# A change to a kernel

A Trainium2 kernel in Tile. Each change is traced through the code before it is run; then its result is given, and at the end why.

## The inputs

From the reference program:

~~~python
D_MODEL = 1024
BATCH = 1
SEQ = 1024
DEPTH = 1
CTX_LEN = 256
GRID_W = 64
EPS = 1e-6
HG_HEADS = 4
HG_DK = 128
HG_DV = 128
HG_KEY_WIDTH = HG_HEADS * HG_DK
HG_WIDTH = HG_HEADS * HG_DV
HG_CHUNK = 16
CM_CHUNK = 128
CM_GROUPS = 4
CM_WIDTH = 512
CM_GROUP_DIM = CM_WIDTH // CM_GROUPS
ROWS_PER_CHUNK = CM_CHUNK // GRID_W
SPLIT_IDX = (HG_KEY_WIDTH, 2 * HG_KEY_WIDTH, 3 * HG_KEY_WIDTH, 3 * HG_KEY_WIDTH + HG_WIDTH,
             3 * HG_KEY_WIDTH + 2 * HG_WIDTH, 3 * HG_KEY_WIDTH + 2 * HG_WIDTH + 2 * CM_WIDTH)
D_IN = 3 * HG_KEY_WIDTH + 2 * HG_WIDTH + 2 * CM_WIDTH + 2 * D_MODEL
N_EXPERTS = 64
TOP_K = 8
N_EXPERT_GROUPS = 8
TOPK_GROUPS = 4
D_EXPERT = 256
D_SHARED = 256
ROUTED_SCALE = 2.5
MOE_BLOCK = 256
kernel_name = 'hybrid_hgrn2_chunkmlp_moe_prefix_dit'
_drawn_inputs = setup_inputs
def setup_inputs(seed: int = 0) -> dict:
    key = jax.random.key(seed)
    ks = jax.random.split(key, 26)
    def nrm(k, shape, scale):
        return jax.random.normal(k, shape, jnp.float32) * scale
    def gain(k, shape):
        return 1.0 + nrm(k, shape, 0.05)
    D = D_MODEL
    return {
        'x': nrm(ks[0], (BATCH, SEQ, D), 1.0),
        'c': nrm(ks[1], (BATCH, D), 1.0),
        'ctx': nrm(ks[2], (BATCH, CTX_LEN, D), 1.0),
        'c_ctx': nrm(ks[3], (D,), 1.0),
        'w_ada': nrm(ks[4], (DEPTH, D, 6 * D), 0.5 * D ** -0.5),
        'b_ada': nrm(ks[5], (DEPTH, 6 * D), 0.02),
        'g_pre_mix': gain(ks[6], (DEPTH, D)),
        'g_post_mix': gain(ks[7], (DEPTH, D)),
        'g_pre_ffn': gain(ks[8], (DEPTH, D)),
        'g_post_ffn': gain(ks[9], (DEPTH, D)),
        'w_in': nrm(ks[10], (DEPTH, D, D_IN), D ** -0.5),
        'lb_logits': nrm(ks[11], (2, DEPTH + 1, HG_KEY_WIDTH), 0.1),
        'g_hgrn_out': gain(ks[12], (DEPTH, HG_DV)),
        'cm_ln_g': gain(ks[13], (DEPTH, CM_WIDTH)),
        'cm_ln_b': nrm(ks[14], (DEPTH, CM_WIDTH), 0.02),
        'w_spatial': nrm(ks[15], (DEPTH, CM_GROUPS, CM_CHUNK, CM_CHUNK), CM_CHUNK ** -0.5),
        'b_spatial': 1.0 + nrm(ks[16], (DEPTH, CM_CHUNK, CM_GROUPS), 0.1),
        'w_branch_a': nrm(ks[17], (DEPTH, HG_WIDTH, D), HG_WIDTH ** -0.5),
        'w_branch_b': nrm(ks[18], (DEPTH, CM_WIDTH, D), CM_WIDTH ** -0.5),
        'w_out': nrm(ks[19], (DEPTH, D, D), D ** -0.5),
        'w_router': nrm(ks[20], (DEPTH, D, N_EXPERTS), D ** -0.5),
        'b_router': nrm(ks[21], (DEPTH, N_EXPERTS), 0.01),
        'w_expert_gu': nrm(ks[22], (DEPTH, N_EXPERTS, D, 2 * D_EXPERT), D ** -0.5),
        'w_expert_down': nrm(ks[23], (DEPTH, N_EXPERTS, D_EXPERT, D), D_EXPERT ** -0.5),
        'w_shared_gu': nrm(ks[24], (DEPTH, D, 2 * D_SHARED), D ** -0.5),
        'w_shared_down': nrm(ks[25], (DEPTH, D_SHARED, D), D_SHARED ** -0.5),
    }
def setup_inputs(seed=0):
    import zlib
    import numpy as np
    out = dict(_drawn_inputs(seed))
    spreads = {}
    factors = {'ctx': 8.0, 'c_ctx': 8.0, 'g_post_ffn': 3.779, 'lb_logits': 6.965, 'cm_ln_b': 4.69}
    for name, (base, spread) in spreads.items():
        noise = np.random.default_rng([zlib.crc32(name.encode()), seed]).standard_normal(out[name].shape)
        drawn = base * np.exp(spread * noise) if base else spread * noise
        out[name] = jnp.asarray(drawn.astype(out[name].dtype))
    for name, factor in factors.items():
        out[name] = (out[name] * factor).astype(out[name].dtype)
    return out
~~~

## The kernel

This version passes the check below. Parts that the changes do not touch are left out, as marked.

~~~python
from contextlib import ExitStack
import concourse.bass as bass
import concourse.tile as tile
from concourse import mybir
from concourse.bass import ds
from concourse.masks import make_identity
from concourse._compat import with_exitstack
F32 = mybir.dt.float32
F32R = mybir.dt.float32r
F16 = mybir.dt.float16
BF16 = mybir.dt.bfloat16
I32 = mybir.dt.int32
AF = mybir.ActivationFunctionType
OP = mybir.AluOpType
AX = mybir.AxisListType
PSUM = bass.MemoryType.PSUM
DRAM = bass.MemoryType.DRAM
P = 128
D = 1024
T = 1024
L = 256
NH = 4
KB = D // P
EPS = 1e-6
NE = 64
STEPS = (64, 64, 64, 63, 60, 53, 46, 39, 33, 28, 19, 15, 12, 10, 7, 7, 3, 3, 3, 2, 2, 1, 1, 1)
# ... lines 27 to 38 stand in the diff
    def dump(name, ap, idx=None):
        if dbg and name in dbg:
            d = dbg[name]
            SP.dma_start(d if idx is None else d[idx], ap)
    cp = ctx.enter_context(tc.tile_pool(name="const", bufs=1))
    wp = ctx.enter_context(tc.tile_pool(name="pass", bufs=1))
    ph1 = ExitStack()
    c1 = ph1.enter_context(tc.tile_pool(name="const1", bufs=1))
    ident = cp.tile([P, P], F32, name="ident")
    make_identity(nc, ident)
    ones = cp.tile([P, P], F32, name="ones")
    V.memset(ones, 1.0)
    smask = c1.tile([P, 512], F32, name="smask")
    V.memset(smask, 1.0)
    V.memset(smask[:, 0:512:16], 0.0)
    smask8 = c1.tile([P, 32], F32, name="smask8")
    V.memset(smask8, 1.0)
    V.memset(smask8[:, 0:32:8], 0.0)
    triF = c1.tile([P, P], I32, name="triF")
    lowS = c1.tile([P, P], I32, name="lowS")
    eye32 = c1.tile([P, 32], I32, name="eye32")
# ... lines 60 to 63 left out
    st_ = wp.tile([P, 3 * P], F32, name="setup", tag="y", bufs=2)
    if True:
        G.iota(pI[:, 0:1], [[0, 1]], base=0, channel_multiplier=1)
        G.iota(colI, [[1, P]], base=0, channel_multiplier=0)
# ... lines 68 to 74 left out
        V.tensor_scalar(c16i, colI, 4, None, op0=OP.arith_shift_right)
# ... lines 76 to 78 left out
        V.tensor_tensor(ge, ge, c16, op=OP.mult)
# ... lines 80 to 82 left out
        V.tensor_scalar(eye32, colF[:, 0:32], pF[:, 2:3], None, op0=OP.is_equal)
    vt = c1.tile([P, 64], F32, name="vt")
    scl = c1.tile([P, KB, 2], F32, name="scl")
    A1 = c1.tile([P, KB, 2], F32, name="A1")
    B1 = c1.tile([P, KB, 2], F32, name="B1")
    lbp = c1.tile([P, 8], F32, name="lbp")
    lbm = c1.tile([P, 8], F32, name="lbm")
    gout = c1.tile([P, 1], F32, name="gout")
    def rsqrt(pool, ss, n, mul, nm):
        v = pool.tile([P, n], F32, name=f"rv{nm}", tag="rv", bufs=3)
        i = pool.tile([P, n], I32, name=f"ri{nm}", tag="ri", bufs=3)
        y = pool.tile([P, n], F32, name=f"ry{nm}", tag="ry", bufs=4)
        t = pool.tile([P, n], F32, name=f"rt{nm}", tag="rt", bufs=3)
        V.tensor_scalar(v, ss, mul, EPS, op0=OP.mult, op1=OP.add)
        V.tensor_scalar(i, v.bitcast(I32), 1, None, op0=OP.arith_shift_right)
        V.tensor_scalar(y.bitcast(I32), i, -1.0, float(0x5F3759DF), op0=OP.mult, op1=OP.add)
        for _ in range(3):
            V.tensor_tensor(t, y, y, op=OP.mult)
            V.scalar_tensor_tensor(t, t, -0.5, v, op0=OP.mult, op1=OP.mult)
            V.scalar_tensor_tensor(y, t, 1.5, y, op0=OP.add, op1=OP.mult)
        return y
    def split(h, l, src, heng="act"):
        if heng == "act":
            A.copy(h, src)
        else:
            V.tensor_copy(h, src)
        V.tensor_sub(l, src, h.bitcast(F32))
    def mm3(ps, terms):
        n = len(terms)
        for i, (ah, al, bh, bl) in enumerate(terms):
            TE.matmul(ps, ah, bh, start=(i == 0), stop=False)
            TE.matmul(ps, ah, bl, start=False, stop=False)
            last = TE.matmul(ps, al, bh, start=False, stop=(i == n - 1))
        return last
    pp = ph1.enter_context(tc.tile_pool(name="p1", bufs=1))
    psp = ph1.enter_context(tc.tile_pool(name="ps1", bufs=1, space=PSUM))
    NT2 = 39
    N4 = 2
    def t2(nm, shape=(P, 512), dt=F32):
        return pp.tile(list(shape), dt, name=nm, tag="t2", bufs=NT2)
    def er(nm, dt=F32):
        return wp.tile([P, 2, 512], dt, name=nm, tag="er", bufs=8)
    def pj(nm, n=512, dt=F32):
        return pp.tile([P, n], dt, name=nm, tag="pj", bufs=17)
    def sm(nm, n):
        return pp.tile([P, n], F32, name=nm, tag="sm", bufs=8)
    def pmm(nm, shape=(P, 512)):
        return psp.tile(list(shape), F32, name=nm, tag="mm", bufs=4)
    def ptr(nm, shape=(P, 512)):
# ... lines 132 to 155 stand in the diff
        for i in range(nt):
# ... lines 157 to 218 stand in the diff
            raw = pp.tile([P, 2, 512], F32, name=f"wr{nm}{kp}", tag="wr", bufs=3)
            SP.dma_start(raw, w_in[kp * 256:(kp + 1) * 256, col:col + 512].rearrange("(k p) f -> p k f", p=P))
            for j in range(2):
                h, l = al(f"w{nm}h{kp}{j}", dt=F32R), al(f"w{nm}l{kp}{j}", dt=F32R)
# ... lines 223 to 228 stand in the diff
        if si == 0:
            hs = [t[:, i] for t in (er(f"hh{sn}{k}", F32R) for k in range(KB // 2)) for i in range(2)]
            ls = [t[:, i] for t in (er(f"hl{sn}{k}", F32R) for k in range(KB // 2)) for i in range(2)]
        elif si == 1:
            hs = [t2(f"hh{sn}{k}", dt=F32R) for k in range(KB)]
            ls = [t2(f"hl{sn}{k}", dt=F32R) for k in range(KB)]
        else:
            hs2 = [t2(f"hh{sn}{k}", (P, 2, 256), F32R) for k in range(KB // 2)]
            ls2 = [t2(f"hl{sn}{k}", (P, 2, 256), F32R) for k in range(KB // 2)]
            hs = [hs2[k // 2][:, k % 2] for k in range(KB)]
# ... lines 239 to 285 stand in the diff
        h = pp.tile([P, nk, P], F32R, name=f"wh{nm}", tag="wh", bufs=2)
        l = wp.tile([P, nk, P], F32R, name=f"wl{nm}", tag="y", bufs=2)
        split(h, l, raw)
        return h, l
    def tokrows(w, si, i, nm):
        ps = pmm(f"ps{nm}")
        for k in range(KB):
            tokpart(ps, w, si, i, k)
        return ps
    def featrows(hw, si, nm):
        n = 512 if si < 2 else 256
# ... lines 297 to 317 stand in the diff
    V.tensor_tensor(lmv, lbv[:, :, 0, :], lbv[:, :, 1, :], op=OP.max)
    le = t2("le", (P, 2, 8))
    for b in range(2):
        V.tensor_tensor(le[:, b].rearrange("p (a k) -> p a k", a=2), lbv[:, :, b, :], lmv, op=OP.subtract)
    A.activation(le, le, AF.Exp)
    V.tensor_tensor(lm, le[:, 0], le[:, 1], op=OP.add)
    V.reciprocal(lm, lm)
    V.tensor_tensor(lbp, le[:, 0], lm, op=OP.mult)
    V.tensor_scalar(lbm, lbp, -1.0, 1.0, op0=OP.mult, op1=OP.add)
    def load_v(h):
        r = []
        for si in (0, 1):
            t = pp.tile([P, 4, P], F32, name=f"vh{h}{si}", tag="v", bufs=4)
            SP.dma_start(t, vsp[si * 512:si * 512 + 512, h * P:(h + 1) * P].rearrange("(b p) e -> p b e", p=P))
            r += [t[:, b] for b in range(4)]
        return r
    def proj(h):
        r = {}
        for nm, col in (("f0", C_FF), ("f1", C_FB), ("q", C_Q)):
            hw = narrow(w_in, col + h * P, f"{nm}{h}")
            for si in (0, 1):
                z = pj(f"{nm}{h}{si}")
                A.copy(z, featrows(hw, si, f"{nm}{h}{si}"))
                r[nm, si] = z
        return r
    def sigmoids(h, r):
        for si in (0, 1):
            for d in range(2):
                z = r[f"f{d}", si]
                m = pj(f"m{h}{d}{si}")
                A.activation(m, z, AF.Sigmoid, scale=-1.0)
                A.activation(z, z, AF.Sigmoid)
                r[f"f{d}", si] = (z, m)
        for si in (0, 1):
            e = t2(f"sq{h}{si}")
            last = A.activation(e, r["q", si], AF.Sigmoid)
            V.tensor_tensor(r["q", si], r["q", si], e, op=OP.mult)
        marks["sig"] = last.ins
    def bc16(ap):
        return ap
    def gates(hs, d, si, sp, sm, q):
        n = 512
        nsb, nch = n // P, n // 16
        nm = f"{hs[0]}{d}{si}"
        w = n // len(hs)
        sub = [(slice(i * w, i * w + w), slice(d * 4 + h, d * 4 + h + 1)) for i, h in enumerate(hs)]
        for cs, ix in sub:
            A.activation(sp[:, cs], sp[:, cs], AF.Ln, bias=lbp[:, ix], scale=lbm[:, ix])
# ... lines 366 to 371 left out
        last, mid = (15, 7) if d == 0 else (0, 8)
        c3 = ch(cc)
        Tl = c3[:, :, last]
        X = pp.tile([P, 4 * nch + nsb], F32, name=f"X{nm}", tag="X", bufs=8)
        In = pp.tile([P, nch], F32, name=f"In{nm}", tag="In", bufs=2)
        if d == 0:
            V.tensor_tensor_scan(In, smask8[:, 0:nch], Tl, 0.0, op0=OP.mult, op1=OP.add)
        else:
            V.tensor_tensor_scan(In[:, ::-1], smask8[:, 0:nch], c3[:, ::-1, last], 0.0, op0=OP.mult, op1=OP.add)
# ... lines 381 to 385 left out
        V.tensor_tensor(b8(FK), tot.unsqueeze(2).broadcast_to((P, nsb, 8)), In8, op=OP.subtract)
# ... lines 387 to 389 left out
        if need:
            V.tensor_tensor(FQ, In, Tl, op=OP.subtract)
            p3 = In8[:, :, 3 if d == 0 else 4].unsqueeze(2).broadcast_to((P, nsb, 4))
            kh = slice(0, 4) if d == 0 else slice(4, 8)
            qh = slice(4, 8) if d == 0 else slice(0, 4)
# ... lines 395 to 398 left out
            T4 = c3.rearrange("p (s c) j -> p s c j", c=4)[:, :, 1:3, last]
# ... lines 400 to 406 left out
        V.tensor_tensor(ch(e), bc(Tl), c3, op=OP.subtract)
        A.activation(e, e, AF.Exp)
        for cs, ix in sub:
            V.scalar_tensor_tensor(e[:, cs], sm[:, cs], lbm[:, ix], e[:, cs], op0=OP.mult, op1=OP.mult)
        ke = e
        r = dict(ke=ke, tot=Xt, FK=bc(FK), FQ=bc(FQ))
        if need:
# ... lines 414 to 416 left out
            A.activation(kd, dm, AF.Exp, scale=-1.0)
            A.activation(dm, dm, AF.Exp)
            marks["exp"] = A.activation(cc, cc, AF.Exp).ins
            V.scalar_tensor_tensor(kd, sm, lbm[:, sub[0][1]], kd, op0=OP.mult, op1=OP.mult)
# ... lines 421 to 440 left out
    def kTrans(h, d, si, g):
        nsb = 4
        pt = ptr(f"pk{h}{d}{si}")
        for s in range(nsb):
            TE.transpose(pt[:, s * P:(s + 1) * P], g["ke"][:, s * P:(s + 1) * P], ident)
        kt = t2(f"kt{h}{d}{si}", (P, nsb * P))
        A.copy(kt, pt[:, 0:nsb * P])
        return kt
    def scores(h, si, gf, gb):
        at = phg(f"at{h}{si}")
        dp = phg(f"dp{h}{si}", (P, 2, 4, 32))
        for s in range(4):
# ... lines 453 to 455 left out
            for g in (0, 64):
                a, b = o + g, o + g + 32
                TE.matmul(at[g:g + 32, b:b + 32], gf["w32"][:, a:a + 32], gf["w32"][:, b:b + 32], start=True, stop=True,
                          tile_position=(0, g))
                TE.matmul(at[g + 32:g + 64, a:a + 32], gb["w32"][:, b:b + 32], gb["w32"][:, a:a + 32], start=True,
                          stop=True, tile_position=(0, g + 32))
            for b in range(4):
                r, a = 32 * b, o + 32 * b
                TE.matmul(at[r:r + 32, a + 16:a + 32], gf["ke"][:, a:a + 32], gf["qe"][:, a + 16:a + 32], start=True,
                          stop=True, tile_position=(0, r))
                TE.matmul(at[r:r + 32, a:a + 16], gb["ke"][:, a:a + 32], gb["qe"][:, a:a + 16], start=True, stop=True,
                          tile_position=(0, r))
                TE.matmul(dp[r:r + 32, 0, s], gf["kd"][:, a:a + 32], gf["qd"][:, a:a + 32], start=True, stop=True,
                          tile_position=(0, r))
                TE.matmul(dp[r:r + 32, 1, s], gb["kd"][:, a:a + 32], gb["qd"][:, a:a + 32], start=True, stop=True,
                          tile_position=(0, r))
        at_s = t2(f"ats{h}{si}")
        A.copy(at_s, at)
        dg = t2(f"dg{h}{si}", (P, 2, 4, 32))
        G.memset(dg[:, 0], 0.0)
        e4 = eye32.unsqueeze(1).broadcast_to((P, 4, 32))
        V.copy_predicated(dg[:, 0], e4, dp[:, 1])
        V.tensor_tensor(dg[:, 0], dg[:, 0], dp[:, 0], op=OP.add)
        A.copy(dg[:, 1], dp[:, 1])
# ... lines 480 to 485 left out
    asp = dr.tile([512, T], F32, name="asp")
    def hgrn(h, pr):
        g, kt = {}, {}
        hs = slice(h * P, (h + 1) * P)
        vh = load_v(h)
        ats = []
        for si in range(2):
            for d in range(2):
                g[d, si] = gates([h], d, si, *pr[f"f{d}", si], pr["q", si])
            ats.append(scores(h, si, g[0, si], g[1, si]))
# ... lines 496 to 499 left out
        for d in range(2):
# ... lines 501 to 508 left out
            for (si, b), (so, bo) in zip(lat[:-1], lat[1:]):
                pu = ptr(f"pu{h}{d}{si}{b}", (P, P))
# ... lines 511 to 514 left out
        for si in range(2):
            po = phg(f"po{h}{si}")
            for b in range(4):
                bs = slice(b * P, (b + 1) * P)
# ... lines 519 to 521 left out
            on = t2(f"on{h}{si}")
            ss = pp.tile([P, 4], F32, name=f"hss{h}{si}", tag="hss", bufs=2)
            for b in range(4):
                bs = slice(b * P, (b + 1) * P)
                A.activation(on[:, bs], po[:, bs], AF.Square, accum_out=ss[:, b:b + 1])
            rs = rsqrt(pp, ss, 4, 1.0 / P, f"h{h}{si}")
            for b in range(4):
                bs = slice(b * P, (b + 1) * P)
                V.tensor_scalar(on[:, bs], po[:, bs], rs[:, b:b + 1], None, op0=OP.mult)
            pt = ptr(f"pa{h}{si}")
            for b in range(4):
                bs = slice(b * P, (b + 1) * P)
                TE.transpose(pt[:, bs], on[:, bs], ident)
            A.activation(on, pt, AF.Copy, scale=gout)
            marks["asp"] = SP.dma_start(asp[hs, si * 512:si * 512 + 512], on)
    s_ctx = {}
    zc = {}
    def context_proj():
        for d in range(2):
            for hp in range(2):
                z = pj(f"zc{d}{hp}")
                for j in range(2):
                    hw = narrow(w_in, (C_FF, C_FB)[d] + (hp * 2 + j) * P, f"c{d}{hp}{j}")
                    A.copy(z[:, j * 256:j * 256 + 256], featrows(hw, 2, f"c{d}{hp}{j}"))
                zc[d, hp] = z
    def context_sig():
        for k, z in zc.items():
            m = pj(f"mc{k[0]}{k[1]}")
            A.activation(m, z, AF.Sigmoid, scale=-1.0)
            A.activation(z, z, AF.Sigmoid)
            zc[k] = (z, m)
    def context():
        vc = []
        for b in range(2):
            t = t2(f"vc{b}")
            SP.dma_start(t, vsp[T + b * P:T + b * P + P, :])
            vc.append(t)
        for (d, hp), (z, m) in zc.items():
# ... lines 560 to 562 left out
            for j in range(2):
                h = hp * 2 + j
                st = pp.tile([P, P], F32, name=f"sx{h}{d}", tag="sx", bufs=8)
# ... lines 566 to 576 left out
    def spatial():
# ... lines 578 to 598 left out
        for si in range(2):
            for i in range(4):
                ps = tokrows(wv, si, i, f"cv{si}{i}")
# ... lines 602 to 607 left out
                rs = rsqrt(pp, ag[:, 1:2], 1, 1.0, f"l{si}{i}")
                V.tensor_scalar(va, va, ag[:, 0:1], rs, op0=OP.subtract, op1=OP.mult)
                vn.append(va)
        for g in range(4):
            hw = narrow(w_in, C_U + g * P, f"u{g}")
            for si in range(2):
# ... lines 614 to 620 left out
                ps = featrows(hw, si, f"u{g}{si}")
# ... lines 622 to 645 left out
        V.tensor_tensor(g_, g_, e, op=OP.mult)
        V.tensor_tensor(a, a, g_, op=OP.mult)
# ... lines 648 to 651 left out
    def branch_b():
        for j in range(KB):
            wg = narrow(w_in, C_GB + j * P, f"gb{j}")
            wb = narrow(wbb, j * P, f"bb{j}", 4)
            for si in range(2):
                ps = featrows(wg, si, f"gb{j}{si}")
# ... lines 658 to 666 left out
    def wo_part(k):
        raw = pp.tile([P, 2, 512], F32, name=f"wro{k}", tag="wr", bufs=3)
        SP.dma_start(raw, w_out[k * P:(k + 1) * P, :].rearrange("p (h f) -> p h f", h=2))
        hs = []
        for hf in range(2):
# ... lines 672 to 676 left out
    def branch_a():
        mk = marks["ysp", 7].ins
        for j in range(KB):
            wa = narrow(wba, j * P, f"ba{j}", 4)
# ... lines 681 to 701 left out
    def ada_rows(ms):
        for m in ms:
# ... lines 704 to 712 left out
            ps = ptr(f"pad{m}")
            TE.matmul(ps, ones, acc, start=True, stop=True)
            bb = pp.tile([P, 512], F32, name=f"bad{m}", tag="bb", bufs=1)
# ... lines 716 to 734 left out
    def choose(i, s_, r):
# ... lines 736 to 740 left out
        V.tensor_tensor(sel, s_, brb, op=OP.add)
        g3 = lambda a, n: a.rearrange("p (g j) -> p g j", j=n)
        s8 = g3(sel, 8)
        hi, lo = g3(cut(32), 4), g3(cut(32), 4)
# ... lines 745 to 758 left out
        V.tensor_tensor(gm, gr, gs, op=OP.not_equal)
# ... lines 760 to 768 left out
        V.tensor_scalar(s_, s_, wsum, 2.5, op0=OP.mult, op1=OP.mult)
# ... lines 770 to 772 left out
        si, b = i // 4, i % 4
        bs = slice(b * P, (b + 1) * P)
        ps = [pmm(f"po{i}{hf}") for hf in range(2)]
        for hf in range(2):
            mm3(ps[hf], [(yT[k, si][0][:, bs], yT[k, si][1][:, bs]) + wo[k][hf] for k in range(KB)])
        s2 = pp.tile([P, 2], F32, name=f"ys{i}", tag="ys", bufs=2)
        sq = pp.tile([P, 512], F32, name=f"ysq{i}", tag="go", bufs=2)
        for hf in range(2):
            A.activation(sq, ps[hf], AF.Square, accum_out=s2[:, hf:hf + 1])
        V.tensor_tensor(s2[:, 0:1], s2[:, 0:1], s2[:, 1:2], op=OP.add)
        rs = rsqrt(pp, s2[:, 0:1], 1, 1.0 / D, f"y{i}")
        x1 = al(i)
        for hf in range(2):
# ... lines 786 to 795 left out
        for hf in range(2):
            A.activation(sq, x1[hf], AF.Square, accum_out=s3[:, hf:hf + 1])
        V.tensor_tensor(s3[:, 0:1], s3[:, 0:1], s3[:, 1:2], op=OP.add)
        rs = rsqrt(pool, s3[:, 0:1], 1, 1.0 / D, f"z{i}")
        for hf in range(2):
# ... lines 801 to 806 left out
        for hf in range(2):
# ... lines 808 to 820 left out
                    r = pp.tile([P, D], F32, name=f"arow{i}", tag="wr", bufs=3)
# ... lines 822 to 848 left out
        for dst, steps, f, unit in ((capc, STEPS, OP.is_lt, 16.0), (basc, TSTEPS, OP.min, 128.0)):
# ... lines 850 to 875 left out
    ep = ex.enter_context(tc.tile_pool(name="ex", bufs=1, reuse_waits="tile"))
    eps = ex.enter_context(tc.tile_pool(name="eps", bufs=1, space=PSUM, reuse_waits="tile"))
# ... lines 878 to 897 left out
    class Weights:
        def __init__(self, gu, down, nm):
            self.gu, self.down, self.nm = gu, down, nm
            self.raw, self.g, self.d, self.nload = [], [], {}, 0
        def load(self, n=6, q=SP):
            for kp in range(self.nload, min(self.nload + n, 6)):
                raw = wp.tile([P, 2, 512], F32, name=f"er{self.nm}{kp}", tag="er", bufs=8)
                if kp < 4:
                    last = q.dma_start(raw, self.gu(kp * 256, 256).rearrange("o (k p) f -> p (o k) f", p=P))
                else:
                    last = q.dma_start(raw, self.down((kp - 4) * P, P).rearrange("o p (h f) -> p (o h) f", h=2))
# ... lines 909 to 911 left out
        def split(self, n=6):
            for _ in range(min(n, len(self.raw))):
                kp, raw = self.raw.pop(0)
                h = ep.tile([P, 2, 512], F32R, name=f"eh{self.nm}{kp}", tag="eh", bufs=12)
                l = ep.tile([P, 2, 512], F32R, name=f"el{self.nm}{kp}", tag="el", bufs=12)
                split(h, l, raw)
                for j in range(2):
                    if kp < 4:
                        self.g.append((h[:, j], l[:, j]))
                    else:
                        self.d[kp - 4, j] = (h[:, j], l[:, j])
# ... lines 923 to 925 left out
    def rows_in(gx, R, off, x2, nm):
        n = 4 if R > 64 else 8
        for k0 in range(0, KB, n):
            pt = epst(f"px{nm}{k0}")
            for k in range(n):
                TE.transpose(pt[:, k * R:(k + 1) * R], gx[0:R, (k0 + k) * P:(k0 + k + 1) * P], ident[0:R, 0:R])
            ks = slice(k0, k0 + n)
# ... lines 933 to 950 left out
    def unit_in(gs_, rows, slot, nm):
# ... lines 952 to 955 left out
        def tile_in(j):
            gx, R, wt = gs_[j], rows[j][1], wts[j]
            rows_in(gx, R, j * P, x2, f"{nm}{j}")
            if wt is not None:
                wj = ep.tile([P, NE], F32, name=f"wj{nm}{j}", tag="wj", bufs=2)
                sl = slot if isinstance(slot, float) else slot[0:R]
                V.scalar_tensor_tensor(wj[0:R], rank[0:R], sl, gx[0:R, D:HX], op0=OP.is_equal, op1=OP.mult,
                                       accum_out=wt[0:R])
        tile_in(0)
        return C, x2, wts, (lambda: tile_in(1)) if len(rows) > 1 else None
    def unit_up(u, wg, nm, mid=None):
# ... lines 967 to 981 left out
        for b in range(4):
            fs = slice(b * P, (b + 1) * P)
# ... lines 984 to 998 left out
    def unit_act(u, a, nm):
        C = u[0]
        if C <= P:
            pt = epst(f"pt{nm}")
# ... lines 1003 to 1031 left out
    for s in order:
        first = sum(ntile[:s])
        rows = [(idx[:, first + j:first + j + 1], min(P, ncap[s] - j * P)) for j in range(ntile[s])]
        if P < ncap[s] < 2 * P:
            units.append((s, rows, float(s), f"{s}_"))
        else:
            units += [(s, [r], float(s), f"{s}_{j}") for j, r in enumerate(rows)]
    sw_ = Weights(lambda r, n: w_shared_gu[0:1, r:r + n, :], lambda r, n: w_shared_down[0:1, r:r + n, :], "s")
    G.dma_start(sx0, h2x[0:P, 0:D])
    sw_.load(q=G)
    scr = ep.tile([P, NSCR], F32, name="scr")
    gxs += [ep.tile([P, HX], F32, name=f"gx{i}") for i in range(NG)]
    for t in gxs:
        G.memset(t, 0.0)
    weights = {"s": sw_}
    seq = ["s"] + order
    def reserve(s):
        with tc.issue_after(marks[f"{seq[max(seq.index(s) - 2, 0)]}"]):
            reg = SP.value_load(eid[0:1, s:s + 1], min_val=0, max_val=NE - 1)
        weights[s] = dyn_expert(reg, f"{s}")
    def advance(s, n):
# ... lines 1053 to 1055 left out
        w.split(n)
# ... lines 1057 to 1065 left out
    def step(n):
# ... lines 1067 to 1071 left out
        if n < len(units):
            s, rows, slot, nm = units[n]
            us[n] = unit_in(fetched.pop(n), rows, slot, nm)
        advance(nx, 2)
        def mid(m=n - 2):
            if m >= 0:
                ta[m] = unit_act(us[m], pa.pop(m), units[m][3])
# ... lines 1079 to 1081 left out
        if 0 <= n - 1 < len(units):
            s, _, _, nm = units[n - 1]
            pa[n - 1] = unit_up(us[n - 1], weights[s].g, nm, mid)
        elif n >= 2:
            mid()
        if n >= 2:
            s, rows, _, nm = units[n - 2]
            unit_down(rows, ta.pop(n - 2), weights[s].d, us.pop(n - 2)[2], nm)
        advance(nx, 2)
    views, used = {}, [0]
    def rtile(nm, shape, dt=F32, tag=None):
# ... lines 1093 to 1114 left out
    ch6 = ep.tile([P, 512], F32, name="ch6", tag="el", bufs=12)
    r7 = ep.tile([P, 2, 512], F32, name="r7", tag="eh", bufs=12)
    wr7 = r7[:, 0].rearrange("p (k e) -> p k e", k=KB)
    G.dma_start(wr7, w_router[0].rearrange("(k p) e -> p k e", p=P))
    f7 = ep.tile([P, 2, 512], F32, name="f7", tag="el", bufs=12)
    step(0)
    sw_.split()
    step(1)
    step(2)
    out_h2(7, x1_7, ep, f7[:, 0])
# ... lines 1125 to 1129 left out
    V.tensor_scalar(tid, tid, 1.0, None, op0=OP.add)
    coi = rtile("coi", (P, NTT), I32)
    cof = rtile("cof", (P, NTT), F16)
    G.iota(coi, [[1, NTT]], base=0, channel_multiplier=0)
    A.copy(cof, coi)
# ... lines 1135 to 1142 left out
    TE.matmul(pos, ust, mbf, start=True, stop=False)
# ... lines 1144 to 1158 left out
    V.tensor_scalar(rd, ident[0:NE, 0:NE], rc, None, op0=OP.mult)
# ... lines 1160 to 1167 left out
    TE.matmul(pei, ebc, psl, start=True, stop=True)
# ... lines 1169 to 1174 left out
    TE.matmul(pcap, capb, psl, start=True, stop=True)
    TE.matmul(pbas, basb, psl, start=True, stop=True)
    bas, cap = rtile("bas", (P, NE)), rtile("cap", (P, NE))
    V.tensor_copy(cap, pcap)
    A.copy(bas, pbas)
    ov, ovi, nb, ob = rtile("ov", (P, NE)), rtile("ovi", (P, NE), I32), rtile("nb", (P, NE)), rtile("ob", (P, NE))
    V.tensor_tensor(ov, cnt, cap, op=OP.subtract)
    V.tensor_scalar(ovi, ov, 0.0, 127.0, op0=OP.max, op1=OP.add)
    V.tensor_scalar(ovi, ovi, 7, None, op0=OP.arith_shift_right)
    V.tensor_copy(nb, ovi)
    V.tensor_tensor_scan(ob, one_r, nb, 0.0, op0=OP.mult, op1=OP.add)
    V.tensor_copy(novi[:, 0:1], ob[:, NE - 1:NE])
    V.tensor_tensor(ob, ob, nb, op=OP.subtract)
    jmp = rtile("jmp", (P, NE))
    V.tensor_scalar(jmp, ob, 128.0, float(NT_STATIC * 128), op0=OP.mult, op1=OP.add)
    V.tensor_tensor(jmp, jmp, cap, op=OP.subtract)
    V.tensor_tensor(jmp, jmp, bas, op=OP.subtract)
    bt = lambda a: a.unsqueeze(1).broadcast_to((P, KB, NE))
    V.tensor_tensor(dst, pos, bt(cap), op=OP.is_ge)
    V.tensor_tensor(dst, dst, bt(jmp), op=OP.mult)
    V.tensor_tensor(dst, dst, bt(bas), op=OP.add)
    V.scalar_tensor_tensor(dst, pos, 1.0, dst, op0=OP.add, op1=OP.add)
    V.tensor_tensor(dst, dst, mbf, op=OP.mult)
# ... lines 1198 to 1203 left out
    V.tensor_scalar(d2, di, 7, None, op0=OP.arith_shift_right)
    V.tensor_copy(da, d2)
    V.tensor_scalar(d2, di, 127, None, op0=OP.bitwise_and)
# ... lines 1207 to 1209 left out
    def tokens(js):
        with tc.issue_after(marks["down"].ins):
# ... lines 1212 to 1215 left out
    for i in range(KB):
        oa = ep.tile([P, 8, NTT], F16, name=f"oa{i}", tag="eh", bufs=12)
        ob_ = ep.tile([P, 8, P], F16, name=f"ob{i}", tag="el", bufs=12)
        for k in range(8):
            j = slice(i * 8 + k, i * 8 + k + 1)
            V.tensor_scalar(oa[:, k], cof, da[:, j], tid[:, i:i + 1], op0=OP.is_equal, op1=OP.mult)
            V.tensor_scalar(ob_[:, k], cof[:, 0:P], db[:, j], None, op0=OP.is_equal)
        hot.append((oa, ob_))
        if i % 2:
            step(3 + i // 2)
            tokens({5: range(4), 7: range(4, 6)}.get(i, ()))
# ... lines 1227 to 1229 left out
    V.tensor_scalar(dmy, pF[:, 0:1], float(T + 1), None, op0=OP.add)
    emp = rtile("emp", (P, NTT), tag="coi")
    V.tensor_scalar(emp, pix, 0.0, dmy, op0=OP.is_equal, op1=OP.mult)
# ... lines 1233 to 1243 left out
    V.tensor_tensor(jg, jg, jl, op=OP.mult)
    poe = pos[:, 0, 0:NOV]
    TE.matmul(poe, ebc, jg, start=True, stop=True)
# ... lines 1247 to 1250 left out
    TE.matmul(pos_, rbc, jg, start=True, stop=True)
    V.tensor_copy(ovs, pos_)
    dump("idx", idx)
    dump("eid", eid)
    dump("novi", novi)
    gxs += [scr[:, i * HX:(i + 1) * HX] for i in range(2)]
    for t in gxs[NG:]:
        G.memset(t, 0.0)
    for n in range(8, len(units) + 2):
        step(n)
    x1s = [ep.tile([P, D], F32, name=f"fx{i}", tag="eh" if i < 4 else "el", bufs=12) for i in range(8)]
    g2 = wp.tile([P, D], F32, name="g2", tag="y", bufs=2)
    for i in range(8):
        SP.dma_start(x1s[i], x1d[i * P:(i + 1) * P])
    arow_load(g2, 3)
    nov = nc.values_load(novi[0:1, 0:1], min_val=0, max_val=NOV)
    with tc.For_i(0, nov, 1) as it:
        reg = SP.value_load(ove[0:1, ds(it, 1)], min_val=0, max_val=NE - 1)
        w = dyn_expert(reg, "o")
        w.load()
        w.split()
        ic = ep.tile([P, 1], I32, name="ic")
        V.tensor_copy(ic, idx[:, ds(it + NT_STATIC, 1)])
        so = ep.tile([P, 1], F32, name="so")
        V.tensor_copy(so, ovs[:, ds(it, 1)])
        rows = [(ic, P)]
        u = unit_in(unit_fetch(rows, so), rows, so, "o")
        unit_down(rows, unit_act(u, unit_up(u, w.g, "o"), "o"), w.d, u[2], "o")
    fs = [ep.tile([P, D], F32, name=f"f{i}", tag="eh" if i < 4 else "el", bufs=12) for i in range(8)]
    fsq = ep.tile([P, KB], F32, name="fsq")
# ... lines 1281 to 1296 stand in the diff
        "w_out", "w_router", "b_router", "w_expert_gu", "w_expert_down", "w_shared_gu", "w_shared_down"]
def kernel(**inputs):
    import numpy as _np
    import concourse.bacc as _bacc
    from concourse.bass_utils import run_bass_kernel_spmd as _run
    nc = _bacc.Bacc("TRN2", target_bir_lowering=False, num_devices=1)
    arrays, args = {}, []
    for name in _INS:
        a = _np.ascontiguousarray(inputs[name])
        arrays[f"in_{name}_dram"] = a
        args.append(nc.dram_tensor(f"in_{name}_dram", a.shape, mybir.dt.from_np(a.dtype), kind="ExternalInput").ap())
    args.append(nc.dram_tensor("out_0_dram", (1, T, D), F32, kind="ExternalOutput").ap())
    with tile.TileContext(nc) as tc:
        layer(tc, *args)
    r = _run(nc, [arrays], core_ids=[0])
    return r.results[0]["out_0_dram"]
~~~

## The check

Each version is built for the chip and then run in the instruction-level simulator with its race detector on. The run must end, and the outputs must be finite and agree with the reference within bounds. A version can fail by a data race, a semaphore race, a deadlock, NaN or inf, wrong values, a read of memory that it has not written, or a refusal by the build. The simulator fills memory that was never written with NaN and refuses most reads of bytes that still belong to an earlier tile. Tile gives a tile its slot at its first write; tiles of one tag take their slots in the order in which the code first writes them, while other ready work may be reordered; a deadlock over slots is found when the kernel is built.

## Change 1, to the kernel above

~~~diff
--- before.py
+++ after.py
@@ -27,12 +27,29 @@
 TSTEPS = STEPS[::8]
 NT_STATIC = sum(TSTEPS)
 C_Q, C_FF, C_FB, C_I, C_G, C_U, C_V, C_GA, C_GB = 0, 512, 1024, 1536, 2048, 2560, 3072, 3584, 4608
+class InOrder:
+    def __init__(self, tc, eng):
+        self.tc, self.eng, self.on, self.last = tc, eng, False, None
+    def __getattr__(self, name):
+        f = getattr(self.eng, name)
+        if not self.on:
+            return f
+        def call(*a, **k):
+            with self.tc.issue_after(self.last) if self.last is not None else ExitStack():
+                i = f(*a, **k)
+            self.last = i.ins
+            return i
+        return call
 @with_exitstack
 def layer(ctx: ExitStack, tc, x, c, cx, c_ctx, w_ada, b_ada, g_pre_mix, g_post_mix, g_pre_ffn, g_post_ffn, w_in,
           lb_logits, g_hgrn_out, cm_ln_g, cm_ln_b, w_spatial, b_spatial, w_branch_a, w_branch_b,
           w_out, w_router, b_router, w_expert_gu, w_expert_down, w_shared_gu, w_shared_down, out, dbg=None):
     nc = tc.nc
-    V, A, G, TE, SP = nc.vector, nc.scalar, nc.gpsimd, nc.tensor, nc.sync
+    G = nc.gpsimd
+    V, A, TE, SP = (InOrder(tc, e) for e in (nc.vector, nc.scalar, nc.tensor, nc.sync))
+    def in_order(on, *engines):
+        for e in engines:
+            e.on, e.last = on, None
     x, cx = x[0], cx[0]
     w_ada, w_in, w_out = w_ada[0], w_in[0], w_out[0]
     wba, wbb = w_branch_a[0], w_branch_b[0]
@@ -132,24 +149,9 @@
         return psp.tile(list(shape), F32, name=nm, tag="tr", bufs=2)
     def phg(nm, shape=(P, 512)):
         return psp.tile(list(shape), F32, name=nm, tag="hg", bufs=2)
-    crow = t2("crow", (16, P))
-    SP.dma_start(crow[0:8], c.rearrange("o (k p) -> (o k) p", p=P))
-    A.dma_start(crow[8:16], c_ctx.rearrange("(k p) -> k p", p=P))
-    vrow = t2("vrow", (48, P))
-    A.dma_start(vrow[0:8], g_pre_mix.rearrange("o (k p) -> (o k) p", p=P))
-    A.dma_start(vrow[8:24], b_ada[:, 0:2048].rearrange("o (k p) -> (o k) p", p=P))
-    A.dma_start(vrow[24:40], lb_logits.rearrange("a b (k p) -> (a b k) p", p=P))
-    A.dma_start(vrow[40:44], cm_ln_g.rearrange("o (k p) -> (o k) p", p=P))
-    A.dma_start(vrow[44:48], cm_ln_b.rearrange("o (k p) -> (o k) p", p=P))
-    A.dma_start(gout, g_hgrn_out.rearrange("o p -> p o"))
-    pc = ptr("pc", (P, 16))
-    TE.transpose(pc, crow, ident[0:16, 0:16])
-    sg_ = t2("sg_", (P, 16))
-    A.activation(sg_, pc, AF.Sigmoid)
-    V.tensor_tensor(scl.rearrange("p k s -> p s k"), pc.rearrange("p (s k) -> p s k", s=2),
-                    sg_.rearrange("p (s k) -> p s k", s=2), op=OP.mult)
     marks = {}
     SEG = [("a", x, 0, 4, 0), ("b", x, 512, 4, 0), ("c", cx, 0, 2, 1)]
+    in_order(True, V, A, TE, SP)
     def seg_load(si, q, al):
         sn, src, r0, nt, s = SEG[si]
         xt = [al(f"x{sn}{i}") for i in range(nt)]
@@ -157,62 +159,52 @@
             for hf in range(2):
                 (q or (A, SP)[hf]).dma_start(xt[i][hf], src[r0 + i * P:r0 + (i + 1) * P, hf * 512:(hf + 1) * 512])
         return xt
+    sums = {}
+    def seg_squares(si, xt, i):
+        sn = SEG[si][0]
+        if i == 0:
+            sums[si] = sm(f"ss{sn}", 4)
+        sq = t2(f"sq{sn}{i}")
+        s2 = sm(f"s2{sn}{i}", 2)
+        for hf in range(2):
+            A.activation(sq, xt[i][hf], AF.Square, accum_out=s2[:, hf:hf + 1])
+        V.tensor_tensor(sums[si][:, i:i + 1], s2[:, 0:1], s2[:, 1:2], op=OP.add)
     def seg_norm(si, xt):
         sn, src, r0, nt, s = SEG[si]
-        ss = sm(f"ss{sn}", 4)
-        for i in range(nt):
-            sq = t2(f"sq{sn}{i}")
-            s2 = sm(f"s2{sn}{i}", 2)
-            for hf in range(2):
-                A.activation(sq, xt[i][hf], AF.Square, accum_out=s2[:, hf:hf + 1])
-            V.tensor_tensor(ss[:, i:i + 1], s2[:, 0:1], s2[:, 1:2], op=OP.add)
-        rs = rsqrt(pp, ss[:, 0:nt], nt, 1.0 / D, f"x{sn}")
+        rs = rsqrt(pp, sums[si][:, 0:nt], nt, 1.0 / D, f"x{sn}")
         for i in range(nt):
             for hf in range(2):
-                marks["norm"] = V.tensor_scalar(xt[i][hf], xt[i][hf], rs[:, i:i + 1], None, op0=OP.mult)
+                V.tensor_scalar(xt[i][hf], xt[i][hf], rs[:, i:i + 1], None, op0=OP.mult)
+            yield
     def two(tag, bufs):
         def al(nm):
             t = (wp if tag == "y" else pp).tile([P, 2, 512], F32, name=nm, tag=tag, bufs=bufs)
             return [t[:, 0], t[:, 1]]
         return al
+    crow = t2("crow", (16, P))
+    SP.dma_start(crow[0:8], c.rearrange("o (k p) -> (o k) p", p=P))
+    A.dma_start(crow[8:16], c_ctx.rearrange("(k p) -> k p", p=P))
     xt0 = seg_load(0, None, lambda nm: [t2(nm + "l"), t2(nm + "h")])
-    seg_norm(0, xt0)
-    scl32 = c1.tile([P, KB, 32], F32, name="scl32")
-    V.memset(scl32, 0.0)
-    V.tensor_copy(scl32[:, :, 0:2], scl)
-    sel2 = c1.tile([P, 2], F32, name="sel2")
-    V.tensor_copy(sel2, eye32[:, 0:2])
-    def ada_first(m, fill=iter(())):
-        ps = phg(f"pad_{m}")
-        for k0 in (0, 4):
-            was = [(t2 if m == 1 else pj)(f"wa{m}{k}") for k in range(k0, k0 + 4)]
-            for g in range(4):
-                last = SP.dma_start(was[g], w_ada[(k0 + g) * P:(k0 + g + 1) * P, m * 512:(m + 1) * 512])
-            for _ in range(4):
-                next(fill, None)
-            mm = None
-            for g in (3, 0, 1, 2):
-                with tc.issue_after(mm.ins) if mm else ExitStack():
-                    i = TE.matmul(ps[32 * g:32 * g + 32], scl32[:, k0 + g], was[g], start=(k0 == 0), stop=(k0 == 4),
-                                  tile_position=(0, 32 * g))
-                mm = mm or i
-        mrow = t2(f"mrow{m}")
-        V.tensor_copy(mrow, ps)
-        pada = ptr(f"pada{m}", (P, 4, 2))
-        for j in range(4):
-            TE.matmul(pada[:, j], mrow[:, j * P:(j + 1) * P], sel2, start=True, stop=True)
-        n = m * 4
-        for s in range(2):
-            if m < 2:
-                V.tensor_tensor(B1[:, n:n + 4, s], pada[:, :, s], vt[:, 24 + n:28 + n], op=OP.add)
-            else:
-                V.tensor_tensor(A1[:, n - 8:n - 4, s], pada[:, :, s], vt[:, 24 + n:28 + n], op=OP.add)
-                V.tensor_tensor(A1[:, n - 8:n - 4, s], A1[:, n - 8:n - 4, s], vt[:, 8 + n:12 + n], op=OP.mult)
-        return last.ins
-    pv = ptr("pv", (P, 48))
-    TE.transpose(pv, vrow, ident[0:48, 0:48])
-    V.tensor_copy(vt[:, 16:64], pv)
-    V.tensor_scalar(vt[:, 32:40], vt[:, 32:40], 1.0, None, op0=OP.add)
+    vrow = t2("vrow", (48, P))
+    vecs = [(vrow[0:8], g_pre_mix.rearrange("o (k p) -> (o k) p", p=P)),
+            (vrow[8:24], b_ada[:, 0:2048].rearrange("o (k p) -> (o k) p", p=P)),
+            (vrow[24:40], lb_logits.rearrange("a b (k p) -> (a b k) p", p=P)),
+            (vrow[40:44], cm_ln_g.rearrange("o (k p) -> (o k) p", p=P)),
+            (vrow[44:48], cm_ln_b.rearrange("o (k p) -> (o k) p", p=P)),
+            (gout, g_hgrn_out.rearrange("o p -> p o"))]
+    wat = {}
+    def ada_load(m):
+        for k in range(KB):
+            wat[m, k] = (t2 if m == 1 else pj)(f"wa{m}{k}")
+            SP.dma_start(wat[m, k], w_ada[k * P:(k + 1) * P, m * 512:(m + 1) * 512])
+            if m == 0 and k in (1, 2, 3, 5, 6, 7):
+                SP.dma_start(*vecs.pop(0))
+    raws = {}
+    def wide_load(kps):
+        for kp in kps:
+            raws[kp] = pp.tile([P, 2, 512], F32, name=f"wri{kp}", tag="wr", bufs=3)
+            SP.dma_start(raws[kp], w_in[kp * 256:(kp + 1) * 256, C_I:C_I + 512].rearrange("(k p) f -> p k f", p=P))
+    wi = []
     def wide(col, nm, al, kps=range(4)):
         r = []
         for kp in kps:
@@ -223,6 +215,45 @@
                 split(h, l, raw[:, j])
                 r.append((h, l))
         return r
+    def wide_split(kp):
+        for j in range(2):
+            h, l = pj(f"wih{kp}{j}", dt=F32R), pj(f"wil{kp}{j}", dt=F32R)
+            split(h, l, raws[kp][:, j])
+            wi.append((h, l))
+    pc = ptr("pc", (P, 16))
+    TE.transpose(pc, crow, ident[0:16, 0:16])
+    sg_ = t2("sg_", (P, 16))
+    A.activation(sg_, pc, AF.Sigmoid)
+    V.tensor_tensor(scl.rearrange("p k s -> p s k"), pc.rearrange("p (s k) -> p s k", s=2),
+                    sg_.rearrange("p (s k) -> p s k", s=2), op=OP.mult)
+    scl32 = c1.tile([P, KB, 32], F32, name="scl32")
+    V.memset(scl32, 0.0)
+    V.tensor_copy(scl32[:, :, 0:2], scl)
+    sel2 = c1.tile([P, 2], F32, name="sel2")
+    V.tensor_copy(sel2, eye32[:, 0:2])
+    pads, mrows, padas = {}, {}, {}
+    def ada_mm(m, k0):
+        if k0 == 0:
+            pads[m] = phg(f"pad_{m}")
+        for g in (3, 0, 1, 2):
+            TE.matmul(pads[m][32 * g:32 * g + 32], scl32[:, k0 + g], wat[m, k0 + g], start=(k0 == 0), stop=(k0 == 4),
+                      tile_position=(0, 32 * g))
+    def ada_row(m):
+        mrows[m] = t2(f"mrow{m}")
+        V.tensor_copy(mrows[m], pads[m])
+    def ada_col(m):
+        pada = ptr(f"pada{m}", (P, 4, 2))
+        for j in range(4):
+            TE.matmul(pada[:, j], mrows[m][:, j * P:(j + 1) * P], sel2, start=True, stop=True)
+        n = m * 4
+        if m < 2:
+            for s in range(2):
+                V.tensor_tensor(B1[:, n:n + 4, s], pada[:, :, s], vt[:, 24 + n:28 + n], op=OP.add)
+        else:
+            for s in range(2):
+                V.tensor_tensor(A1[:, n - 8:n - 4, s], pada[:, :, s], vt[:, 24 + n:28 + n], op=OP.add)
+            for s in range(2):
+                V.tensor_tensor(A1[:, n - 8:n - 4, s], A1[:, n - 8:n - 4, s], vt[:, 8 + n:12 + n], op=OP.mult)
     hh, hl = [], []
     def seg_mod_tiles(si):
         sn = SEG[si][0]
@@ -239,47 +270,124 @@
             ls = [ls2[k // 2][:, k % 2] for k in range(KB)]
         hh.append(hs)
         hl.append(ls)
-    def seg_mod(si, xt, ks=range(KB)):
+    pts = {}
+    def turn(si, xt, k):
+        sn, src, r0, nt, s = SEG[si]
+        pts[si, k] = ptr(f"pt{sn}{k}")
+        for i in range(nt):
+            TE.transpose(pts[si, k][:, i * P:(i + 1) * P], xt[i][k // 4][:, (k % 4) * P:(k % 4 + 1) * P], ident)
+    def modulate(si, k):
         sn, src, r0, nt, s = SEG[si]
         n = nt * P
-        if ks[0] == 0:
+        if k == 0:
             seg_mod_tiles(si)
-        hs, ls = hh[si], hl[si]
-        for k in ks:
-            pt = ptr(f"pt{sn}{k}")
-            for i in range(nt):
-                TE.transpose(pt[:, i * P:(i + 1) * P], xt[i][k // 4][:, (k % 4) * P:(k % 4 + 1) * P], ident)
-            f = t2(f"f{sn}{k}")
-            A.activation(f[:, 0:n], pt[:, 0:n], AF.Identity, bias=B1[:, k, s:s + 1], scale=A1[:, k, s:s + 1])
-            V.tensor_copy(hs[k], f[:, 0:n])
-            V.tensor_sub(ls[k], f[:, 0:n], hs[k].bitcast(F32))
-            dump("hT", f[:, 0:n], (slice(k * P, (k + 1) * P), slice([0, 512, 1024][si], [0, 512, 1024][si] + n)))
+        f = t2(f"f{sn}{k}")
+        A.activation(f[:, 0:n], pts[si, k][:, 0:n], AF.Identity, bias=B1[:, k, s:s + 1], scale=A1[:, k, s:s + 1])
+        V.tensor_copy(hh[si][k], f[:, 0:n])
+        V.tensor_sub(hl[si][k], f[:, 0:n], hh[si][k].bitcast(F32))
+        dump("hT", f[:, 0:n], (slice(k * P, (k + 1) * P), slice([0, 512, 1024][si], [0, 512, 1024][si] + n)))
     def tokpart(ps, w, si, i, k):
         ah, al = (t[si][k][:, i * P:(i + 1) * P] for t in (hh, hl))
         for a, b in ((ah, w[k][0]), (ah, w[k][1]), (al, w[k][0])):
             TE.matmul(ps, a, b, start=(k == 0 and a is ah and b is w[k][0]), stop=(k == KB - 1 and a is al))
-    wi, vps = [], [pmm(f"psv0{i}") for i in range(4)]
-    def first_values(ks):
-        for k in ks:
-            for i in range(4):
-                yield tokpart(vps[i], wi, 0, i, k)
-    for h in range(2):
-        fill = first_values(range(4)) if h else iter(())
-        for m in (h, h + 2):
-            mk = ada_first(m, fill)
-        with tc.issue_after(mk):
-            wi += wide(C_I, "i", pj, range(2 * h, 2 * h + 2))
-        if h:
-            tags = iter(("wh", "y") * 2)
-            with tc.issue_after(mk):
-                xt1 = seg_load(1, SP, lambda nm: two(next(tags), 2)(nm))
-                xt2 = seg_load(2, SP, lambda nm: [pp.tile([P, 512], F32, name=f"{nm}{hf}", tag="v", bufs=4) for hf in range(2)])
-            seg_norm(1, xt1)
-        seg_mod(0, xt0, range(4 * h, 4 * h + 4))
-    for _ in fill:
+    dr = ctx.enter_context(tc.tile_pool(name="dram", bufs=1, space=DRAM))
+    vsp = dr.tile([T + L, 512], F32, name="vsp")
+    vps = {}
+    def vals(si, k, tiles):
+        for i in tiles:
+            if k == 0:
+                vps[si, i] = pmm(f"psv{si}{i}")
+            tokpart(vps[si, i], wi, si, i, k)
+    def vals_out(si, i):
+        t = t2(f"v{si}{i}")
+        A.copy(t, vps[si, i])
+        r0 = SEG[si][2] + i * P + (T if si == 2 else 0)
+        SP.dma_start(vsp[r0:r0 + P, :], t)
+    ada_load(0)
+    ada_load(2)
+    wide_load((0, 1))
+    for i in range(4):
+        seg_squares(0, xt0, i)
+    ada_mm(0, 0)
+    ada_mm(0, 4)
+    norm = seg_norm(0, xt0)
+    next(norm)
+    next(norm)
+    ada_row(0)
+    for _ in norm:
         pass
-    for _ in first_values(range(4, 8)):
-        pass
+    pv = ptr("pv", (P, 48))
+    TE.transpose(pv, vrow, ident[0:48, 0:48])
+    V.tensor_copy(vt[:, 16:64], pv)
+    last = V.tensor_scalar(vt[:, 32:40], vt[:, 32:40], 1.0, None, op0=OP.add)
+    marks["norm"] = last
+    ada_mm(2, 0)
+    ada_col(0)
+    ada_mm(2, 4)
+    ada_row(2)
+    ada_load(1)
+    ada_load(3)
+    wide_load((2, 3))
+    tags = iter(("wh", "y") * 2)
+    xt1 = seg_load(1, SP, lambda nm: two(next(tags), 2)(nm))
+    xt2 = seg_load(2, SP, lambda nm: [pp.tile([P, 512], F32, name=f"{nm}{hf}", tag="v", bufs=4) for hf in range(2)])
+    in_order(False, SP)
+    turn(0, xt0, 0)
+    turn(0, xt0, 1)
+    wide_split(0)
+    ada_col(2)
+    modulate(0, 0)
+    modulate(0, 1)
+    vals(0, 0, range(4))
+    turn(0, xt0, 2)
+    wide_split(1)
+    modulate(0, 2)
+    ada_mm(1, 0)
+    vals(0, 1, range(4))
+    turn(0, xt0, 3)
+    modulate(0, 3)
+    ada_mm(1, 4)
+    ada_row(1)
+    vals(0, 2, range(4))
+    ada_mm(3, 0)
+    ada_col(1)
+    ada_mm(3, 4)
+    ada_row(3)
+    wide_split(2)
+    vals(0, 3, range(2))
+    ada_col(3)
+    turn(0, xt0, 4)
+    modulate(0, 4)
+    turn(0, xt0, 5)
+    vals(0, 3, range(2, 4))
+    modulate(0, 5)
+    wide_split(3)
+    seg_squares(1, xt1, 0)
+    steps = [(si, k) for si in range(3) for k in range(KB)]
+    xts = (xt0, xt1, xt2)
+    side = {(0, 4): lambda: seg_squares(1, xt1, 1),
+            (0, 5): lambda: (seg_squares(1, xt1, 2), seg_squares(1, xt1, 3), [None for _ in seg_norm(1, xt1)]),
+            (1, 0): lambda: seg_squares(2, xt2, 0), (1, 1): lambda: seg_squares(2, xt2, 1),
+            (1, 2): lambda: [None for _ in seg_norm(2, xt2)]}
+    for n in range(4, len(steps)):
+        si, k = steps[n]
+        nt = SEG[si][3]
+        ahead = steps[n + 2] if n + 2 < len(steps) else None
+        if k < KB - 2:
+            turn(ahead[0], xts[ahead[0]], ahead[1])
+            modulate(*ahead)
+            side.get((si, k), lambda: None)()
+            vals(si, k, range(nt))
+        elif k == KB - 2:
+            for i in range(nt):
+                vals(si, k, (i,))
+                vals(si, k + 1, (i,))
+                if ahead and i < 2:
+                    a = steps[n + 2 + i]
+                    turn(a[0], xts[a[0]], a[1])
+                    modulate(*a)
+                vals_out(si, i)
+    in_order(False, V, A, TE)
     def narrow(w, col, nm, nk=KB):
         raw = pp.tile([P, nk, P], F32, name=f"wr{nm}", tag="wr", bufs=3)
         SP.dma_start(raw, w[:, col:col + P].rearrange("(k p) f -> p k f", p=P))
@@ -297,21 +405,6 @@
         ps = pmm(f"ps{nm}")
         mm3(ps[:, 0:n], [(hw[0][:, k], hw[1][:, k], hh[si][k], hl[si][k]) for k in range(KB)])
         return ps[:, 0:n]
-    dr = ctx.enter_context(tc.tile_pool(name="dram", bufs=1, space=DRAM))
-    vsp = dr.tile([T + L, 512], F32, name="vsp")
-    def values(si):
-        for i in range(SEG[si][3]):
-            ps = tokrows(wi, si, i, f"v{si}{i}") if si else vps[i]
-            t = t2(f"v{si}{i}")
-            A.copy(t, ps)
-            r0 = SEG[si][2] + i * P + (T if si == 2 else 0)
-            SP.dma_start(vsp[r0:r0 + P, :], t)
-    values(0)
-    seg_norm(2, xt2)
-    seg_mod(1, xt1)
-    values(1)
-    seg_mod(2, xt2)
-    values(2)
     lbv = vt[:, 40:56].rearrange("p (a b k) -> p a b k", a=2, b=2)
     lm = t2("lm", (P, 8))
     lmv = lm.rearrange("p (a k) -> p a k", a=2)
@@ -1281,16 +1374,17 @@
     for i in range(8):
         SP.dma_start(fs[i], acc[i * P:(i + 1) * P])
         dump("f", fs[i], slice(i * P, (i + 1) * P))
-    for j, (lo, hi) in enumerate(((0, 3), (3, 8))):
+    for lo, hi in ((0, 4), (4, 8)):
         for i in range(lo, hi):
             sq = wp.tile([P, D], F32, name=f"fq{i}", tag="er", bufs=8)
             A.activation(sq, fs[i], AF.Square, accum_out=fsq[:, i:i + 1])
-        rs = rsqrt(ep, fsq[:, lo:hi], hi - lo, 1.0 / D, f"f{j}")
+            fg = wp.tile([P, D], F32, name=f"fg{i}", tag="er", bufs=8)
+            V.tensor_tensor(fg, fs[i], g2, op=OP.mult)
+            fs[i] = fg
+        rs = rsqrt(ep, fsq[:, lo:hi], hi - lo, 1.0 / D, f"f{lo}")
         for i in range(lo, hi):
-            f = fs[i]
-            V.scalar_tensor_tensor(f, f, rs[:, i - lo:i - lo + 1], g2, op0=OP.mult, op1=OP.mult)
-            (G if i % 2 == 0 and i < 7 else V).tensor_tensor(f, f, x1s[i], op=OP.add)
-            SP.dma_start(out[0, i * P:(i + 1) * P], f)
+            V.scalar_tensor_tensor(x1s[i], fs[i], rs[:, i - lo:i - lo + 1], x1s[i], op0=OP.mult, op1=OP.add)
+            SP.dma_start(out[0, i * P:(i + 1) * P], x1s[i])
     ex.close()
 _INS = ["x", "c", "ctx", "c_ctx", "w_ada", "b_ada", "g_pre_mix", "g_post_mix", "g_pre_ffn", "g_post_ffn", "w_in",
         "lb_logits", "g_hgrn_out", "cm_ln_g", "cm_ln_b", "w_spatial", "b_spatial", "w_branch_a", "w_branch_b",
~~~

### Trace

1. The diff, hunk by hunk.
- `InOrder` wraps V, A, TE and SP. While `on`, each call is issued after the previous call through the same wrapper. G stays bare.
- The prologue drops the early vector loads. `crow`, `vrow` and `gout` are loaded later (t2, c1).
- `seg_norm` is divided into `seg_squares` (tags sm, t2) and a generator.
- `ada_first` becomes `ada_load`, `ada_mm`, `ada_row` and `ada_col` (pj, t2, hg, t2, tr).
- `wide_load`/`wide_split` take wr (3) and pj (17).
- `seg_mod` becomes `turn` (tr, 2 slots) and `modulate` (er or t2).
- `vals`/`vals_out` take mm (4) and t2, and write `vsp`.
- The old `values` sequence is removed. A hand-written schedule replaces it.
- The last hunk groups the final rows 4 and 4, adds `fg` in er (8), and stores `x1s`.

2. The wrapper. `in_order(True, V, A, TE, SP)` resets `last` to None, so each engine's first call has no edge. `last` is always on the same engine, since DMAs from A and activations both pass through A. The edges follow program order and cannot cycle alone, but they remove freedom to reorder around a full pool.

3. Tag pj, 17 slots. `ada_load(0)` and `ada_load(2)` take 16. `ada_load(3)` takes the 17th, and its other seven need `wa0*` released by `ada_mm(0, 0)` and `ada_mm(0, 4)`, which wait only on earlier loads and `scl32`. One slot is then left from wa0 and eight come from wa2, so `wide_split(0)` and `wide_split(1)` (4 tiles each) fit. `wide_split(2)` needs wa3 released; `ada_mm(3, 4)` stands before it on TE and needs no later tile. After all splits, 16 are live. Closed.

4. Tag wr, 3 slots. `raws[0]`, `raws[1]`, `raws[2]`, then `raws[3]` waits for `wide_split(0)`. SP holds the `xt1` and `xt2` loads behind that DMA. Does `wide_split(0)` need either? It reads `raws[0]` and writes pj tiles, so no.

5. Tag t2, 39 slots. Before segment 1 the order is crow 1, xt0 8, sg_ 1, vrow 1, sq 4, mrow 2 and wa1 8: 25. Segment 1 adds 16 h/l tiles, by which time wa1, crow and the squares are released. Segment 2 adds 8 while xt0 is gone. This does not fill the pool.

6. Vectors. `vrow` has five DMAs and `gout` one. `ada_load(0)` pops at k in (1, 2, 3, 5, 6, 7), six pops for six entries. All 48 rows are written before `TE.transpose(pv, vrow, ...)`. `pv` precedes `ada_col(0)`, so `vt` is ready.

7. Tag tr, 2 slots (`tag="tr", bufs=2`), in order of first writes:
- `pc`: read by the Sigmoid and the `scl` multiply, then released.
- `pv`: read by `V.tensor_copy(vt[:, 16:64], pv)`, then released.
- `pada0`: read by the two B1 adds in `ada_col(0)`, then released.
- `pta0` by `turn(0, xt0, 0)`.
- `pta1` by `turn(0, xt0, 1)`.
- `pada2` by `ada_col(2)`.
- only then `modulate(0, 0)` and `modulate(0, 1)`.
The question is which event frees a slot for `pada2`. `pta0` and `pta1` hold both slots.

8. The only reader of `pta0` is `A.activation(f[:, 0:n], pts[si, k][:, 0:n], AF.Identity, bias=B1[:, k, s:s + 1], scale=A1[:, k, s:s + 1])` in `modulate(0, 0)`. It reads `A1[:, 0, 0]`. For m = 2, `ada_col` has n = 8 and writes `A1[:, n - 8:n - 4, s]`, that is A1[:, 0:4]. Those writes read `pada[:, :, s]`, which is `pada2`. Nothing else writes A1[:, 0:4]. `pta1` is likewise read only with `A1[:, 1, 0]`.

9. The cycle is therefore: `pada2` first write waits for the release of `pta0` or `pta1`; each release waits for its `modulate` activation; that activation waits for A1; A1 waits for `pada2`. Could `pada2` be written before the turns? Tiles of one tag are first written in code order, and the TE wrapper is on, so the transposes of both turns precede the `pada2` matmuls. No schedule removes the edge.

10. Could the earlier tiles leave a slot spare? Even with `pada0` released, two slots minus two turns is zero. A third is not available either: mm 4, tr 2 and hg 2 fill the 8 PSUM banks, each tile of [P, 512] fp32 being one 2 KiB bank, and a smaller `pada2` still takes a slot of its tag.

11. Other places in the schedule. `ada_col(1)` follows `modulate(0, 3)` and `ada_col(3)` precedes `turn(0, xt0, 4)`, so tr has slots there. hg gets pad_0, pad_2, pad_1 and pad_3, each released by its `ada_row` copy. In `ada_mm`, g = 3, 0, 1, 2 write separate 32-partition quadrants of one bank, and the Trainium skill on PSUM gives a start flag's clear only the quadrants written, so k0 = 4 accumulates correctly. The column tiles use all rows, so no row tiles meet.

12. `vals`: mm has four tiles, psv00 to psv03. In the `k == KB - 2` branch, `vals_out(0, i)` frees each before `vals(1, 0, ...)` starts. `modulate` for steps n + 2 and n + 3 is placed at i = 0 and 1, so h/l for the next segment exist before its `vals`.

13. Final hunk: er holds `fq` and `fg` per row, at most four live `fg` plus squares per group, and the first group's are freed by its `scalar_tensor_tensor`. The result is (f·g2)·rs + x1, the same formula.

14. Weighing: the cycle over the tr slots in steps 7 to 9 is certain on every schedule and would be met at build time, before any value is computed. No other fault was found. The forecast is a deadlock over PSUM slots between `pta0`, `pta1` and `pada2`.

Verdict before the run: it deadlocks (chance of passing: 3 in 100).

### Result

The version deadlocked.

~~~text
DeadlockException: Deadlock detected!
Tile bad1_6126 (needed by I-6127, InstDMACopy from kernel.py::809) is waiting for a slot of tag 'bb' of pool 'p1' (bufs=1); all of that tag's slots are held by bad0_5985.
Tile pada2_340 (needed by I-341, InstMatmult from kernel.py::39) is waiting for a slot of tag 'tr' of pool 'ps1' (bufs=2); all of that tag's slots are held by pta0_322, pta1_327.
Tile wrc000_1067 (needed by I-1068, InstDMACopy from kernel.py::393) is waiting for a slot of tag 'wr' of pool 'p1' (bufs=3); all of that tag's slots are held by wri1_186, wri2_298, wri3_300.
If the tiles on a line above must be live at the same time, raise bufs= for their tag or give some of them another tag.
  line 1403, in kernel: with tile.TileContext(nc) as tc:
~~~

## Trying a fix

Steps 7 to 9 found it: the message's `pada2_340` waits for tag `tr` (bufs=2), held by `pta0_322` and `pta1_327`. Likely the `bb` and `wr` lines follow from that stall. `ada_col(2)` must precede both turns; a third `tr` slot would need a ninth PSUM bank.

~~~diff
--- before.py
+++ after.py
@@ -333,8 +333,8 @@
     xt2 = seg_load(2, SP, lambda nm: [pp.tile([P, 512], F32, name=f"{nm}{hf}", tag="v", bufs=4) for hf in range(2)])
     in_order(False, SP)
+    ada_col(2)
     turn(0, xt0, 0)
     turn(0, xt0, 1)
     wide_split(0)
-    ada_col(2)
     modulate(0, 0)
     modulate(0, 1)
~~~

`pada2` now follows `pada0` in `tr`, and its readers need only `mrow2` and `vt`, both produced earlier, so A1[:, 0:4] is ready before either turn's reader. Later turns keep at most two `tr` tiles live, and `pada1` and `pada3` come when both turns before them have readers placed. The pj, wr and hg counts close as well. The risk left is a race or slot fault in left-out lines that the build refusal hid. Chance of passing: 83 in 100.

The patched version passed the check.

The run confirms that with `ada_col(2)` ahead of both turns the build no longer deadlocks and the check passes; the patched version was not run on a chip. The patch cures the fault. It gives up the two turns and `wide_split(0)` ahead of `ada_col(2)`; placing it between the turns also fits two slots, untested, so "must precede both turns" is too strict: as long as `pada2` takes its slot from tag `tr`, it must precede the second. "its readers need only `mrow2` and `vt`" is wrong: the adds read `pada` and `vt`; the matmuls read `mrow2` and `sel2`.

## Why change 1 failed

The deciding rule, that first writes within a tag follow code order, is given with the check: a tile whose result releases the earlier holders of its tag has to be written before those holders fill it. The old kernel also used `ptr` for `pada`, but it ran `ada_first` for m = 0 and 2 before `seg_mod(0, xt0, ...)` made any transpose tile.

On a chip. The build stops while the instructions are being ordered, so no program exists and nothing reaches a chip.

The trace in hindsight. The forecast of the trace was right, and steps 7 to 9 decided it. One wording in step 8 is too wide: "Those writes read `pada[:, :, s]`" holds for the adds into `A1[:, 0:4]`; the multiplies after them read A1 and `vt`. The cycle is unaffected. The counts recompute: pj 16 + 1, banks 4 + 2 + 2 = 8, and the listed t2 terms add to 25. Step 5's t2 list is incomplete, though: it leaves out the `f` tiles of `modulate`, the `sq` tiles of segments 1 and 2 and the `v` tiles of `vals_out`, and counts two `mrow` tiles where all four are written before segment 1. No t2 line stands in the message. Step 4 cleared `wr` by checking `wide_split(0)`, which holds; it did not follow `wide_split(1)`, which the cycle blocks. The patched version settles that the rest of the schedule and the final hunk pass the check once `ada_col(2)` precedes the turns; no run tested either alone.

To carry over. When a reordering moves producers ahead of a step that supplies their consumers' operands, list the first writes of each shared tag in code order and check that no tile needed to make those operands waits for a slot the producers hold.
